# A change to a kernel

A Trainium2 kernel in raw Bass. Each change is traced through the code before it is run; then its result is given, and at the end why.

## The inputs

From the reference program:

~~~python
D_MODEL = 1024
BATCH = 1
SEQ = 1024
DEPTH = 1
N_MIXERS = 3
PLE_DIM = 256
EPS = 1e-6
ATTN_HEADS = 16
ATTN_KV_HEADS = 4
ATTN_HEAD_DIM = 64
WINDOW = 128
ATTN_BLOCK = 128
CONV_WIDTH = 31
SSM_EXPAND = 2
SSM_D_INNER = SSM_EXPAND * D_MODEL
SSM_HEAD_DIM = 64
SSM_HEADS = SSM_D_INNER // SSM_HEAD_DIM
SSM_GROUPS = 8
SSM_STATE = 128
SSM_CONV = 4
SSM_CHUNK = 128
MLP_HIDDEN = 4 * D_MODEL
kernel_name = "hybrid_swa_conformer_ssd_trunk"
~~~

The reference program's inputs, by name, type and shape:

~~~text
x: float32 [1, 1024, 1024]
p: float32 [1, 1, 1024, 256]
mix_norm_g: float32 [1, 1024]
mlp_norm_g: float32 [1, 1024]
ple_norm_g: float32 [1, 1024]
a_wqkv: float32 [1, 1024, 1536]
a_q_norm_g: float32 [1, 64]
a_k_norm_g: float32 [1, 64]
a_sinks: float32 [1, 16]
a_wo: float32 [1, 1024, 1024]
b_w_pw1: float32 [0, 1024, 2048]
b_b_pw1: float32 [0, 2048]
b_w_dw: float32 [0, 31, 1024]
b_b_dw: float32 [0, 1024]
b_ln_g: float32 [0, 1024]
b_ln_b: float32 [0, 1024]
b_w_pw2: float32 [0, 1024, 1024]
b_b_pw2: float32 [0, 1024]
c_w_in: float32 [0, 1024, 6176]
c_w_conv: float32 [0, 4, 4096]
c_b_conv: float32 [0, 4096]
c_dt_bias: float32 [0, 32]
c_A_log: float32 [0, 32]
c_D: float32 [0, 32]
c_norm_g: float32 [0, 2048]
c_w_out: float32 [0, 2048, 1024]
m_w1: float32 [1, 1024, 4096]
m_w2: float32 [1, 4096, 1024]
ple_w_proj: float32 [1, 256, 1024]
ple_w_gate: float32 [1, 1024, 1024]
~~~

## The kernel

This version passes the check below. Parts that the changes do not touch are left out, as marked.

~~~python
from contextlib import ExitStack
import concourse.bass as bass
from concourse import mybir
F32 = mybir.dt.float32
F32R = mybir.dt.float32r
ALU = mybir.AluOpType
ACT = mybir.ActivationFunctionType
AX = mybir.AxisListType
P = 128
BANK = 512
EPS = 1e-6
WO_DVE, WO_POOL = (0, 2, 4, 6), (1, 3, 5, 7)
WARM_UP = 34
HI, LO = 0, 1
PASSES = ((HI, HI), (HI, LO), (LO, HI))
MASKED = -1e30
Q8_HEAD, Q8_TAIL = range(0, 6), range(6, 8)
# ... lines 18 to 24 stand in the diff
            ("z22", (1, 0), (0, 0), ALU.subtract, ((0, 0, ALU.add), (1, 0, ALU.add))),
            ("m1", (0, 0), (1, 1), ALU.add, ((0, 0, ALU.add), (1, 1, ALU.add))),
            ("m6", (0, 0), (0, 1), ALU.add, ((1, 1, ALU.add),)),
            ("m7", (1, 0), (1, 1), ALU.add, ((0, 0, ALU.add),)))
RAW2_WB = (6, 7, 4, 5, 0, 1, 2, 3)
SPILLED = ("z11", "z22", "m1", "m2", "m5", "m6", "m7")
def trunk_layer(nc, x, p, mix_g, mlp_g, ple_g, wqkv, gq, gk, sinks, wo, w1, w2, w_proj, w_gate, out):
    T, D = x.shape
    HD = gq.shape[0]
    H = sinks.shape[0]
    QKV = wqkv.shape[1]
    KV = (QKV // HD - H) // 2
    G = H // KV
    NB = T // P
    KT = D // P
    NG = w1.shape[1] // BANK
    MT = BANK // P
    PT = p.shape[1] // P
    NC = D // BANK
    GROUPS = KV
    assert (KT, NB, G, KV, HD, NG, PT, NC) == (8, 8, 4, 4, 64, 8, 2, 2)
    U_W1 = 12
# ... lines 47 to 56 left out
    with ExitStack() as ctx:
# ... lines 58 to 63 left out
        WA_f = sb("WA_f", [P, 4, 2, 4, BANK], F32, first_wa)
# ... lines 65 to 69 left out
        wo_raw = sb("wo_raw", [P, KT, D], F32)
        RES = sb("RES", [P, NB, D], F32)
# ... lines 72 to 74 left out
        ring = sb("ring", [P, 2, D], F32)
        gain = sb("gain", [P, D], F32)
# ... lines 77 to 108 left out
        xn = sb("xn", [P, D], F32, in_a)
        xb = sb("xb", [P, D], F32, in_a)
# ... lines 111 to 116 left out
        hn = sb("hn", [P, D], F32, in_b)
        only_b = ExitStack()
        xr = sb("xr", [P, D], F32, only_b)
        sb("gap", [P, P // 2], F32, only_b)
        oT = sb("oT", [P, 2, 2, BANK], F32R, only_b)
        only_b.close()
        emb = sb("emb", [P, NB, PT * P], F32, in_b)
        act_buf = sb("act_buf", [P, 2, BANK], F32, in_b)
        in_b.close()
        sig = act_buf
        heads = {"k": kn[:], "q0": qn[:, 0:H // 2 * HD], "q8": qn[:, H // 2 * HD:H * HD]}
        wq_q = WA[:].rearrange("p (s k n) -> p s k n", s=2, k=KT)
        wq_kv = WB[:].rearrange("p (s k n) -> p s k n", s=2, k=KT)
        wo_s = WA[:].rearrange("p (s k n) -> p s k n", s=2, k=KT)
        w1_s = WB[:].rearrange("p (s k n) -> p s k n", s=2, k=KT)
        w2_s = WA[:, 0:8192].rearrange("p (s k n) -> p s k n", s=2, k=MT)
        hid = WA[:, 8192:16384].rearrange("p (s k n) -> p s k n", s=2, k=MT)
        g1_s = WA[:, 0:8192].rearrange("p (s k n) -> p s k n", s=2, k=KT)
        wp_s = WA[:, 8192:12288].rearrange("p (s k n) -> p s k n", s=2, k=PT)
        eT = WA[:, 12288:16384].rearrange("p (s k n) -> p s k n", s=2, k=PT)
        pair = [ctx.enter_context(nc.psum_tensor(f"pair{i}", [P, 2, BANK], F32)) for i in range(4)]
        ps = [pair[i // 2][:, i % 2, :] for i in range(8)]
        a_slot = (slot_ring[:], oT[:].rearrange("p a s n -> p (a s n)").rearrange("p (s k n) -> p s k n", s=2, k=4),
# ... lines 140 to 146 stand in the diff
                 "m1": RES[:, 7, :], "m2": hn[:], "m5": gain[:]}
        z_buf["m6"], z_buf["m7"] = z_buf["z12"], z_buf["z21"]
        def halves(z):
            return z.rearrange("p (m n) -> p m n", m=2)
        def z_of(i):
            th, m = i // MT, i % MT
            return halves(z_buf[f"z{m // 2 + 1}{th + 1}"])[:, m % 2, :]
        def raw_w1(g, h):
            if g % 2 == 1:
                return RES[:, 2 * h:2 * h + 2, :].rearrange("p b (k n) -> p (b k) n", n=BANK)
            return uT_f[:, h, 0:4, BANK:2 * BANK]
        def w1_quadrant(g, khalf, hhalf):
            return raw_w1(g, khalf)[:, :, hhalf * 2 * P:(hhalf + 1) * 2 * P]
# ... lines 160 to 176 stand in the diff
                 act_buf[:].rearrange("p a n -> p (a n)"), hn[:]]
        R2 = len(raw2)
        def landed(n):
            return 16 * (n // R2 + 1) + (16 if n % R2 < len(RAW2_WB) else 0)
        def row_kept(b):
            return 16 * ((U_W1 - b + 7) // 8 + 1)
        units = []
        unit_of = {}
        for t in range(STEPS):
            for what in range(2 if PRODUCTS[t // LAST][2] is None else 3):
                unit_of[t, what] = len(units)
                units.append((t, what))
        sums_of = [t for t in range(STEPS) if PRODUCTS[t // LAST][2] is not None]
        def joined(t):
            return sums_of.index(t) + 1
        def operand(t, which, s):
            k0, n0 = ((0, 1), (0, 0), (1, 1), (1, 0))[t % 4]
            return uT[:, s, 4 * k0 + 2 * which:4 * k0 + 2 * which + 2, n0 * BANK:(n0 + 1) * BANK]
        def unit(t, what):
            return raw2[unit_of[t, what] % R2].rearrange("p (k n) -> p k n", k=2)
        posts = [(j, m, i) for j in range(len(PRODUCTS)) for m in range(4) for i in range(len(PRODUCTS[j][4]))]
# ... lines 198 to 211 left out
        row_moved = [sem(f"row_moved{i}") for i in range(8)]
# ... lines 213 to 264 left out
        wo_half = sem("wo_half")
# ... lines 266 to 270 left out
        hn_ready = sem("hn_ready")
        uT_done = sem("uT_done")
        uT_hi = sem("uT_hi")
        uT_ready = sem("uT_ready")
        z_ready = sem("z_ready")
# ... lines 276 to 281 left out
        z12_part = sem("z12_part")
# ... lines 283 to 286 left out
        a_ready = sem("a_ready")
        prod_done = sem("prod_done")
        z_copied = sem("z_copied")
        z_added = sem("z_added")
        z_clipped = sem("z_clipped")
        zq_ready = sem("zq_ready")
        m_ready = {m: sem(f"{m}_ready") for m in ("m1", "m2", "m5", "m6", "m7")}
# ... lines 294 to 313 left out
        h_kept = nc.dram_tensor("h_kept", [NB, P, D], F32, kind="Internal").ap()
        hid_kept = nc.dram_tensor("hid_kept", [len(SPILLED), LAST, P, D], F32, kind="Internal").ap()
# ... lines 316 to 323 left out
        def split_to(kind, k, s):
            return {"kv": lambda: wq_kv[:, s, 2 * k:2 * k + 2, :],
                    "q0": lambda: wq_q[:, s, 2 * k:2 * k + 2, 0:BANK],
                    "q8": lambda: wq_q[:, s, 2 * k:2 * k + 2, BANK:D],
# ... lines 328 to 338 left out
        def q_heads(X, odd):
            at = 0 if X == "q0" else H // 2
            return slice(at + odd, at + H // 2, 2)
# ... lines 342 to 346 left out
        def _(sp):
# ... lines 348 to 351 left out
            for u in range(U_W1):
# ... lines 353 to 361 left out
                sp.dma_start(RES[:, u % 8, :].rearrange("p (k n) -> p k n", k=2),
                             rows_of(wqkv, u % 4, col, BANK)).then_inc(row_moved[u % 8], 16)
# ... lines 364 to 366 left out
            sp.dma_start(gain[:], mlp_g.partition_broadcast(P)).then_inc(gain_in, 16)
# ... lines 368 to 384 left out
            def spill_h(b):
                sp.wait_ge(h_added, 2 * b + 2)
                sp.dma_start(h_kept[b], RES[:, b, :]).then_inc(row_moved[b], 16)
# ... lines 388 to 392 left out
            def load_w1(g):
                for h in range(2):
                    sp.dma_start(raw_w1(g, h), w1[4 * h * P:4 * (h + 1) * P, g * BANK:(g + 1) * BANK]
                                 .rearrange("(k p) n -> p k n", p=P)).then_inc(w1_in[g % 2], 16)
            def spill(z, g):
                sp.dma_start(hid_kept[SPILLED.index(z), g], z_buf[z]).then_inc(spilled[z], 16)
            sp.wait_ge(hn_ready, 4)
            for b in range(4):
                sp.wait_ge(row_moved[b], row_kept(b))
            load_w1(1)
            sp.wait_ge(z_squared, 2)
            spill("z11", 0)
            sp.wait_ge(z_squared, 8)
            spill("z22", 0)
            sp.wait_ge(z_ready, 8)
            sp.wait_ge(t_sum, 1)
            load_w1(2)
            for m in ("m5", "m1", "m2", "m6", "m7"):
                sp.wait_ge(m_ready[m], 1)
                spill(m, 0)
            for g in range(1, LAST):
# ... lines 414 to 420 stand in the diff
                sp.wait_ge(zq_ready, 4 * (g - 1) + 3)
                spill("z11", g)
                for m in ("m1", "m6", "m5", "m7"):
                    sp.wait_ge(m_ready[m], g + 1)
                    spill(m, g)
            def load_w2(k):
                if k < 2:
                    sp.wait_ge(prod_done, NP)
                else:
                    sp.wait_ge(w_split, U_W2 + k - 1)
                sp.dma_start(ring[:, k % 2, :], w2[LAST * BANK + k * P:LAST * BANK + (k + 1) * P, :]).then_inc(ring_in[k % 2], 16)
            def load_unit(n):
                t, what = units[n]
                left, first, second, how, places = PRODUCTS[t // LAST]
                g = t % LAST
                if n < R2:
                    s, v = ((a_ready, N1), (a_ready, N1), (a_ready, NP - 2), (a_ready, NP - 2), (prod_done, NP - 2),
                            (prod_done, NP - 2), (prod_done, NP - 1), (prod_done, NP - 1), (hid_ready, 1),
                            (prod_done, NP - 3), (prod_done, NP - 3), (spilled["m2"], 16 * LAST))[n]
                    sp.wait_ge(s, v)
                else:
# ... lines 442 to 446 left out
                if what == 0:
                    sp.wait_ge(spilled[left], 16 * (g + 1))
                    src = hid_kept[SPILLED.index(left), g].rearrange("p (k n) -> p k n", k=2)
                else:
                    r, c = first if what == 1 else second
                    at = g * BANK + r * 2 * P
                    src = w2[at:at + 2 * P, c * BANK:(c + 1) * BANK].rearrange("(k p) n -> p k n", p=P)
                sp.dma_start(unit(t, what), src).then_inc(raw2_in[n % R2], 16)
            for n in range(len(units)):
# ... lines 456 to 459 left out
                if units[n] == (7, 1):
                    sp.wait_ge(hid_ready, 4)
                    sp.wait_ge(spilled["m1"], 16 * LAST)
                    sp.wait_ge(spilled["m6"], 16 * LAST)
                    sp.wait_ge(spilled["m7"], 16 * LAST)
                    for b in (4, 5, 6, 7, 0, 1, 2, 3):
                        sp.dma_start(RES[:, b, :], h_kept[b]).then_inc(h_back, 16)
                    sp.wait_ge(spilled["m5"], 16 * LAST)
                    sp.dma_start(gain[:], ple_g.partition_broadcast(P)).then_inc(gain_in, 16)
# ... lines 469 to 484 left out
            for s in range(NB * NC):
                c, b = s // NB, s % NB
                sp.wait_ge(out_ready, s + 1)
                sp.dma_start(out[b * P:(b + 1) * P, c * BANK:(c + 1) * BANK],
                             RES[:, b, c * BANK:(c + 1) * BANK]).then_inc(out_done, 16)
            sp.wait_ge(out_done, 16 * NB * NC)
        @block.gpsimd
        def _(pool):
# ... lines 493 to 498 left out
            def row_norm(squares, var_sem, rstd_sem, b):
                stand(pool, squares, b + 1)
                pool.tensor_scalar(row_var[:], row_ssq[:], 1.0 / D, EPS, ALU.mult, ALU.add).then_inc(var_sem, 1)
# ... lines 502 to 539 left out
            def wo_lo_unit(k):
                pool.wait_ge(wo_hi, k + 1)
                pool.tensor_tensor(wo_s[:, LO, k, :], wo_raw[:, k, :], wo_s[:, HI, k, :].bitcast(F32),
# ... lines 543 to 597 left out
        def _(act):
            def hi_unit(u, kind, k, free=()):
                for s, v in free:
                    wait(act, s, v)
                if isinstance(u, int) and u < U_W1:
                    act.wait_ge(row_moved[u % 8], 16 * (u // 8 + 1))
                    raw = RES[:, u % 8, :]
# ... lines 605 to 607 left out
                dst = split_to(kind, k, HI)
                nc.scalar.activation(dst, shaped(raw, dst), ACT.Copy).then_inc(w_hi, 1)
            def wo_hi_unit(k):
                act.wait_ge(projected["q8"], NB)
                act.wait_ge(wb_in[k], 16)
                nc.scalar.activation(wo_s[:, HI, k, :], wo_raw[:, k, :], ACT.Copy).then_inc(wo_hi, 1)
# ... lines 614 to 617 left out
            def xT_hi_half(b, hf):
                act.wait_ge(xT_done, 2 * b + (1 + hf))
                wait(act, projected["q8"], b)
                nc.scalar.activation(xT[:, HI, 4 * hf:4 * hf + 4, :], tr_bank[hf][:].rearrange("p (k n) -> p k n", k=4),
# ... lines 622 to 643 left out
            def v_hi_part(b):
# ... lines 645 to 648 left out
                nc.scalar.activation(values(1, HI), vnext[:].rearrange("p (v d) -> p v d", v=KV),
                                     ACT.Copy).then_inc(v_hi, 1)
            def k_hi_part(b):
# ... lines 652 to 655 left out
                nc.scalar.activation(kT[:, HI, :, 1, :], ps[6][:].rearrange("p (a n) -> p a n", a=KV),
                                     ACT.Copy, scale=gk_col[:]).then_inc(T_hi["k"], 1)
            def q_hi_part(X, b, odd):
                act.wait_ge(turned[X], b + 1)
                wait(act, scores_ready, 8 * b + (-4 if X == "q0" else 0))
                rows = q_rows(odd, HI)
# ... lines 662 to 672 left out
            def pT_hi_part(t):
                for kt in range(2):
                    act.wait_ge(probs_turned, 2 * t + (1 + kt))
                    wait(act, pv_done, t)
                    nc.scalar.activation(pT[:, HI, kt, :], pT_bank[kt][:], ACT.Copy).then_inc(pT_hi, 1)
            def attention_out(n, j):
# ... lines 679 to 681 left out
                dst = RES[:].rearrange("p b n -> p (b n)")[:, bass.ds(n * D + j * 2 * P, 2 * P)]
# ... lines 683 to 726 left out
            def oT_hi_half(b, hf):
# ... lines 728 to 732 left out
                wait(act, wo_half, 2 * b + (hf - 1))
                src = RES[:].rearrange("p b n -> p (b n)")[:, bass.ds(b * D + hf * BANK, BANK)]
                nc.scalar.activation(oT[:, hf, HI, :], src, ACT.Copy).then_inc(oT_hi, 1)
            act.dma_start(gain[:], mix_g.partition_broadcast(P)).then_inc(gain_in, 16)
# ... lines 737 to 772 left out
            def h_squares(b, summed_sem, base, bb):
                act.wait_ge(attended, NB * GROUPS)
                wait(act, uT_done, 2 * bb)
                stand(act, summed_sem, base + 2 * b + 2)
                src = RES[:].rearrange("p b n -> p (b n)")[:, bass.ds(b * D, D)]
                nc.scalar.activation(hn[:], src, ACT.Square, accum_out=row_ssq[:]).then_inc(h_squared, 1)
            def uT_hi_part(b, bb, banks):
                for hf in range(2):
                    act.wait_ge(pv_done, NB * GROUPS)
                    act.wait_ge(uT_done, 2 * bb + (hf + 1))
                    nc.scalar.activation(uT[:, HI, 4 * hf:4 * hf + 4, bass.ds(b * P, P)],
# ... lines 784 to 787 left out
                    oT_hi_half(b + 1, 0)
                    oT_hi_half(b + 1, 1)
                uT_hi_part(b - 2, b - 2, b_banks(odd))
                h_squares(b - 1, h_added, 0, b - 1)
            h_squares(0, h_added, 0, 0)
            for k in range(2):
                hi_unit(U_W1 + k, "w1", k, [(wo_lo, len(WO_DVE)), (wo_lo_pool, len(WO_POOL))])
            step(2, False)
            with act.Fori(0, (NB - 4) // 2) as i:
                step(2 * i + 3, True)
                step(2 * i + 4, False)
            for k in range(2, 4):
                hi_unit(U_W1 + k, "w1", k)
            step(NB - 1, True, last=True)
            def relu(i):
                act.wait_ge(z_ready, i + 1)
                act.wait_ge(h_added, 2 * NB)
                if i // 2 in (1, 2, 3):
                    b = i // 2 + 3
                    act.wait_ge(row_moved[b], row_kept(b))
                    act.wait_ge(hn_ready, b + 1)
# ... lines 809 to 814 stand in the diff
                if i in (0, 5, 6):
                    act.wait_ge(w1_in[g % 2], 32 * ((g + 1) // 2))
                else:
                    act.wait_ge(a_sum, summed_by(g, i))
                if q == 0:
                    act.wait_ge(w_split, U_W2)
                elif q == 1:
                    act.wait_ge(wo_half, 2 * NB)
                elif q < 4:
                    act.wait_ge(z_ready, 8)
                else:
                    act.wait_ge(prod_done, q - 3)
                nc.scalar.activation(a_slot[q % 4][:, HI], a_source(g, i), ACT.Copy).then_inc(a_hi, 1)
            def take(q):
                g, i = group_of(q)
                if i not in (0, 1, 2, 6):
                    return
                act.wait_ge(prod_done, q + 1)
                y, z = pair[2 if g % 2 == 1 else 3], pair[0]
                if i == 0:
                    act.wait_ge(m_ready["m1"], g)
                    act.wait_ge(m_ready["m5"], g)
                    act.wait_ge(m_ready["m6"], g)
                    act.wait_ge(spilled["z11"], 16 * g)
                    nc.scalar.activation(halves(z_buf["z11"]), y[:], ACT.Copy).then_inc(z_copied, 1)
                if i == 1:
                    act.wait_ge(m_ready["m7"], g)
                    act.wait_ge(spilled["z22"], 16 * g)
                    nc.scalar.activation(halves(z_buf["z22"]), z[:], ACT.Copy).then_inc(z_copied, 1)
                if i == 2:
                    act.wait_ge(spilled["m6"], 16 * g)
                    nc.scalar.activation(halves(z_buf["z12"]), y[:], ACT.Copy).then_inc(z_copied, 1)
                if i == 6:
                    act.wait_ge(spilled["m7"], 16 * g)
                    nc.scalar.activation(halves(z_buf["z21"]), y[:], ACT.Relu).then_inc(z_clipped, 1)
            def op_hi_part(t):
                for which in range(2):
# ... lines 852 to 855 left out
                        act.wait_ge(raw2_in[n % R2], landed(n))
                    if t < 4:
                        act.wait_ge(*((a_ready, N1 * (LAST - 1)), (prod_done, NP - 6), (prod_done, NP - 3),
                                      (prod_done, NP - 1))[t])
                    else:
                        act.wait_ge(step_done, t - 3)
                    nc.scalar.activation(operand(t, which, HI), unit(t, which), ACT.Copy).then_inc(op_hi, 1)
            for i in range(2 * MT):
                if i == 0:
                    act.wait_ge(wo_half, 2 * NB)
                relu(i)
                if i == 0:
                    uT_hi_part(NB - 2, NB - 2, b_banks(False))
                    h_squares(NB - 1, h_added, 0, NB - 1)
                if i == 1:
                    uT_hi_part(NB - 1, NB - 1, b_banks(True))
                if i == 4:
                    t_hi_part(T1)
                if i == 5:
                    t_hi_part(T2)
                if i == 6:
# ... lines 877 to 890 stand in the diff
                    op_hi_part(q - NP + 2)
            take(NP - 1)
            def z_hi_part(n):
                act.wait_ge(prod_done, NP)
                act.wait_ge(zq_ready, 4 * LAST)
                h, th = n % 2, n // 2
                nc.scalar.activation(hid[:, HI, 2 * h:2 * h + 2, th * BANK:(th + 1) * BANK],
                                     halves(z_buf[f"z{h + 1}{th + 1}"]), ACT.Copy).then_inc(hid_hi, 1)
            for t in range(STEPS):
                if t + 2 < STEPS:
                    op_hi_part(t + 2)
                if t < 4:
                    z_hi_part(t)
                elif t < 8:
                    hi_unit(U_W2 + t - 4, "w2", t - 4)
            def uT_hi_part_d(b):
                uT_hi_part(b, NB + b, d_banks(b % 2))
            for a in range(NB):
                if a % 2 == 0:
                    hi_unit(U_GATE0 + a // 2, "w1", a // 2, [(op_ready, 2 * STEPS)])
                if a >= 1:
# ... lines 912 to 922 left out
            for q in range(4):
                act.wait_ge(emb_turned, q + 1)
                act.wait_ge(w2_done, 2 * NB)
                nc.scalar.activation(eT[:, HI, q // 2, (q % 2) * BANK:(q % 2 + 1) * BANK], ps[q][:],
# ... lines 927 to 934 left out
        def _(dve):
            def lo_unit(u, kind, k):
                raw = RES[:, u % 8, :] if isinstance(u, int) and u < U_W1 else ring[:, k % 2, :]
                dst, top = split_to(kind, k, LO), split_to(kind, k, HI)
                dve.wait_ge(w_hi, u + 1)
                nc.vector.tensor_tensor(dst, shaped(raw, dst), top.bitcast(F32), ALU.subtract).then_inc(w_split, 1)
            def x_norm(b):
                dve.wait_ge(x_rstd, b + 1)
                nc.vector.scalar_tensor_tensor(out=xn[:], in0=xb[:], scalar=row_rstd[:], in1=gain[:],
                                               op0=ALU.mult, op1=ALU.mult).then_inc(xn_ready, 1)
            def xT_lo_half(b, hf):
                dve.wait_ge(xT_hi, 2 * b + (1 + hf))
                nc.vector.tensor_tensor(xT[:, LO, 4 * hf:4 * hf + 4, :], tr_bank[hf][:].rearrange("p (k n) -> p k n", k=4),
                                        xT[:, HI, 4 * hf:4 * hf + 4, :].bitcast(F32),
# ... lines 949 to 972 left out
            def k_lo_part(b):
                dve.wait_ge(T_hi["k"], b + 1)
                nc.vector.scalar_tensor_tensor(
                    out=kT[:, LO, :, 1, :], in0=ps[6][:].rearrange("p (a n) -> p a n", a=KV),
                    scalar=gk_col[:], in1=kT[:, HI, :, 1, :].bitcast(F32), op0=ALU.mult,
                    op1=ALU.subtract).then_inc(T_ready["k"], 1)
            def q_lo_part(X, b, odd):
                high, low = q_rows(odd, HI), q_rows(odd, LO)
# ... lines 981 to 985 left out
            def v_lo_part(b):
# ... lines 987 to 989 left out
                nc.vector.tensor_tensor(values(LO), vnext[:].rearrange("p (v d) -> p v d", v=KV),
                                        values(HI).bitcast(F32), ALU.subtract).then_inc(v_ready, 1)
# ... lines 992 to 1020 left out
            def pT_lo_part(t):
                for kt in range(2):
                    dve.wait_ge(pT_hi, 2 * t + (1 + kt))
                    nc.vector.tensor_tensor(pT[:, LO, kt, :], pT_bank[kt][:], pT[:, HI, kt, :].bitcast(F32),
# ... lines 1025 to 1068 left out
            flat = RES[:].rearrange("p b n -> p (b n)")
            def wo_lo_unit(k):
                dve.wait_ge(wo_hi, k + 1)
                nc.vector.tensor_tensor(wo_s[:, LO, k, :], wo_raw[:, k, :], wo_s[:, HI, k, :].bitcast(F32),
                                        ALU.subtract).then_inc(wo_lo, 1)
            def oT_lo_half(b, hf):
                dve.wait_ge(oT_hi, 2 * b + (hf + 1))
                nc.vector.tensor_tensor(oT[:, hf, LO, :], flat[:, bass.ds(b * D + hf * BANK, BANK)],
                                        oT[:, hf, HI, :].bitcast(F32), ALU.subtract).then_inc(oT_ready, 1)
# ... lines 1078 to 1111 left out
            def add_attention(b, odd):
                dve.wait_ge(wo_half, 2 * b + 2)
                dve.wait_ge(xr_in, 16 * b + 16)
                dve.wait_ge(oT_ready, 2 * b + 2)
                for c in range(NC):
                    nc.vector.tensor_tensor(flat[:, bass.ds(b * D + c * BANK, BANK)], ps[2 * odd + c][:],
                                            xr[:, c * BANK:(c + 1) * BANK], ALU.add).then_inc(h_added, 1)
            def h_norm(b, bb, gains):
                dve.wait_ge(gain_in, 16 * gains)
                dve.wait_ge(h_rstd, bb + 1)
                nc.vector.scalar_tensor_tensor(out=hn[:], in0=flat[:, bass.ds(b * D, D)], scalar=row_rstd[:],
                                               in1=gain[:], op0=ALU.mult, op1=ALU.mult).then_inc(hn_ready, 1)
            def uT_lo_part(b, bb, banks):
                for hf in range(2):
                    dve.wait_ge(uT_hi, 2 * bb + (hf + 1))
                    nc.vector.tensor_tensor(uT[:, LO, 4 * hf:4 * hf + 4, bass.ds(b * P, P)],
                                            banks[hf][:].rearrange("p (k n) -> p k n", k=4),
                                            uT[:, HI, 4 * hf:4 * hf + 4, bass.ds(b * P, P)].bitcast(F32),
# ... lines 1130 to 1156 left out
            def t1_first():
                dve.wait_ge(wo_half, 2 * NB)
                dve.wait_ge(uT_ready, 2 * NB)
                nc.vector.tensor_tensor(tsum[T1], u(HI, 0, 1), u(HI, 0, 0), ALU.subtract).then_inc(t_step, 1)
# ... lines 1161 to 1166 left out
            def t2_first():
                dve.wait_ge(t_sum, 1)
                nc.vector.tensor_tensor(tsum[T2], u(HI, 1, 1), tsum[T1], ALU.subtract).then_inc(t_step, 1)
            def t2_second():
                dve.wait_ge(t_step, 3)
                nc.vector.tensor_tensor(tsum[T2], tsum[T2], u(LO, 1, 1), ALU.add).then_inc(t_sum, 1)
            def t3_first():
                dve.wait_ge(t_sum, 2)
                nc.vector.tensor_tensor(tsum[T3], tsum[T2], u(HI, 0, 0), ALU.subtract).then_inc(t_step, 1)
            def t3_second():
                dve.wait_ge(t_step, 5)
                nc.vector.tensor_tensor(tsum[T3], tsum[T3], u(LO, 0, 0), ALU.subtract).then_inc(t_sum, 1)
            def t4_first():
                dve.wait_ge(t_sum, 2)
                nc.vector.tensor_tensor(tsum[T4], u(HI, 1, 0), tsum[T2], ALU.subtract).then_inc(t_step, 1)
            def t4_second():
                dve.wait_ge(t_step, 5)
                nc.vector.tensor_tensor(tsum[T4], tsum[T4], u(LO, 1, 0), ALU.add).then_inc(t_sum, 1)
            def t_lo_part(j):
                dve.wait_ge(t_hi, j + 1)
                nc.vector.tensor_tensor(t_s[:, j, LO], tsum[j], t_s[:, j, HI].bitcast(F32),
                                        ALU.subtract).then_inc(t_ready, 1)
            def a_sum_part(g, i):
                if i not in (1, 2, 3, 4):
                    return
# ... lines 1192 to 1199 stand in the diff
                    add = nc.vector.tensor_tensor(dst, a_source(g, 1), w1_quadrant(g, 0, 0), ALU.subtract)
                if i == 3:
# ... lines 1202 to 1218 stand in the diff
                dve.wait_ge(a_hi, q + 1)
                nc.vector.tensor_tensor(a_slot[q % 4][:, LO], a_source(g, i), a_slot[q % 4][:, HI].bitcast(F32),
                                        ALU.subtract).then_inc(a_ready, 1)
            def join_chains(q):
                g, i = group_of(q)
                name, place = joined_after(q)
                if name is None:
                    return
                dve.wait_ge(prod_done, q + 1)
                y, z, x = pair[2 if g % 2 == 1 else 3], pair[0], pair[1]
                buf = halves(z_buf[name])
                if name == "z21":
# ... lines 1231 to 1237 stand in the diff
                    dve.wait_ge(z12_part, 1)
                nc.vector.tensor_tensor(buf, chain[:], buf, ALU.add).then_inc(z_added, 1)
            def square_joined(q):
                g, i = group_of(q)
                name, place = joined_after(q)
                if name in (None, "z21"):
                    return
                dve.wait_ge(z_added, 3 * (g - 1) + place)
                buf = z_buf[name]
                nc.vector.scalar_tensor_tensor(out=buf, in0=buf, scalar=0.0, in1=buf, op0=ALU.max,
                                               op1=ALU.mult).then_inc(zq_ready, 1)
            def sum_quadrants(m, g):
                x, y, op = {"m1": ("z11", "z22", ALU.add), "m2": ("z12", "z22", ALU.add),
                            "m5": ("z11", "z21", ALU.add), "m6": ("z12", "z11", ALU.subtract),
                            "m7": ("z21", "z22", ALU.subtract)}[m]
# ... lines 1253 to 1263 stand in the diff
                    return
                for what in (1, 2):
                    n = unit_of[t, what]
                    dve.wait_ge(raw2_in[n % R2], landed(n))
                nc.vector.tensor_tensor(unit(t, 1), unit(t, 1), unit(t, 2), PRODUCTS[t // LAST][3]).then_inc(b_joined, 1)
            def op_lo_part(t):
                for which in range(2):
                    dve.wait_ge(op_hi, 2 * t + which + 1)
# ... lines 1272 to 1277 stand in the diff
                    h_norm(NB - 1, NB - 1, 2)
                if i == 1:
                    uT_lo_part(NB - 1, NB - 1, b_banks(True))
                if i == 2:
                    t1_first()
                    t1_second()
                if i == 3:
                    t1_third()
                    t2_first()
                if i == 4:
                    t2_second()
                    t_lo_part(T1)
                if i == 5:
                    early_sums()
# ... lines 1292 to 1327 stand in the diff
                if place == 6 and g < LAST:
                    sum_quadrants("m2", g)
                if place == 0 and q > 0:
                    sum_quadrants("m5", g - 1)
                if place == 1 and q > N1:
                    sum_quadrants("m7", g - 1)
                if q >= NP - 3:
                    join_w2(q - NP + 3)
            join_chains(NP - 1)
            def z_lo_part(n):
                h, th = n % 2, n // 2
                dst, top = (hid[:, s, 2 * h:2 * h + 2, th * BANK:(th + 1) * BANK] for s in (LO, HI))
                dve.wait_ge(hid_hi, n + 1)
                nc.vector.tensor_tensor(dst, halves(z_buf[f"z{h + 1}{th + 1}"]), top.bitcast(F32),
                                        ALU.subtract).then_inc(hid_ready, 1)
            def post(n):
                b, c, op = post_tile(n)
                dve.wait_ge(step_done, (posts[n][0] + 1) * LAST)
                earlier = [x for x in range(n) if post_tile(x)[0:2] == (b, c)]
                if earlier:
                    dve.wait_ge(posted, earlier[-1] + 1)
# ... lines 1349 to 1352 left out
                nc.vector.tensor_tensor(RES[:, b, cols], RES[:, b, cols], bank[:], op).then_inc(posted, 1)
# ... lines 1354 to 1367 left out
            def add_group(b, c):
# ... lines 1369 to 1372 left out
                nc.vector.tensor_tensor(RES[:, b, cols], ps[4 + a % 4][:], RES[:, b, cols],
# ... lines 1374 to 1382 left out
            def add_gated(s):
# ... lines 1384 to 1390 left out
                nc.vector.tensor_tensor(RES[:, b, cols], RES[:, b, cols], sig[:, s % 2, :],
                                        ALU.add).then_inc(out_ready, 1)
            uT_lo_part(NB - 1, 2 * NB - 1, d_banks(True))
            for q in range(4):
                cols = slice((q % 2) * BANK, (q % 2 + 1) * BANK)
                dve.wait_ge(eT_hi, q + 1)
                nc.vector.tensor_tensor(eT[:, LO, q // 2, cols], ps[q][:], eT[:, HI, q // 2, cols].bitcast(F32),
# ... lines 1398 to 1407 left out
        def _(pe):
# ... lines 1409 to 1418 left out
            def project(X, b, first_block=False, kts=range(KT)):
# ... lines 1420 to 1424 left out
                w, at = {"k": (wq_kv, 0), "q0": (wq_q, 0), "q8": (wq_q, BANK)}[X]
                for kt in kts:
                    if first_block and kt % 2 == 0:
                        pe.wait_ge(w_split, 4 * PARTS.index(X) + kt // 2 + 1)
                    for i, (s, m) in enumerate(PASSES):
                        mm = nc.tensor.matmul(proj_bank[X][:], xT[:, s, kt, :], w[:, m, kt, at:at + BANK],
# ... lines 1431 to 1452 left out
            def scores(n, j):
# ... lines 1454 to 1457 left out
                for r in range(G):
                    dst = score_bank[r // 2][:, (r % 2) * 2 * P:(r % 2 + 1) * 2 * P]
                    for m in (HI, LO):
                        mm = nc.tensor.matmul(dst, qT[:, G * j + r, :], kT[:, m, j, :, :].rearrange("p a n -> p (a n)"),
                                              start=(m == HI), stop=(m == LO))
# ... lines 1463 to 1473 left out
            def weigh_values(n, j):
# ... lines 1475 to 1479 left out
                for kt in range(2):
                    for s, m in PASSES:
                        for odd in range(2):
                            at = 2 * HD * j + (0 if odd else HD)
                            mm = nc.tensor.matmul(pv_bank[:, 0:2 * P], vz[:, kt, s, at:at + 2 * HD],
# ... lines 1485 to 1516 left out
            def project_out(b, odd, ks=range(KT)):
# ... lines 1518 to 1523 left out
                for k in ks:
# ... lines 1525 to 1527 left out
                    if isinstance(b, int) and b == 0:
                        if k in WO_DVE:
                            pe.wait_ge(wo_lo, WO_DVE.index(k) + 1)
                        else:
                            pe.wait_ge(wo_lo_pool, WO_POOL.index(k) + 1)
# ... lines 1533 to 1537 left out
                    if k % 4 == 3:
                        mm.then_inc(wo_half, 1)
# ... lines 1540 to 1564 left out
            def turn_h(b, bb, banks):
                pe.wait_ge(hn_ready, bb + 1)
# ... lines 1567 to 1570 left out
                for hf in range(2):
                    for k in range(4):
                        kt = 4 * hf + k
                        mm = nc.tensor.transpose(banks[hf][:, k * P:(k + 1) * P], hn[:, kt * P:(kt + 1) * P], ident[:])
                    mm.then_inc(uT_done, 1)
# ... lines 1576 to 1583 left out
            for i in range(2 * MT):
# ... lines 1585 to 1592 left out
                    pe.wait_ge(uT_ready, 2 * NB)
                wait(pe, z_squared, i - 3)
                for kt in range(KT):
                    for q, (s, r) in enumerate(PASSES):
                        mm = nc.tensor.matmul(ps[i % 4][:], w1_s[:, s, kt, m * P:(m + 1) * P],
                                              uT[:, r, kt, th * BANK:(th + 1) * BANK],
                                              start=(kt == 0 and q == 0), stop=(kt == KT - 1 and q == 2))
                mm.then_inc(z_ready, 1)
                if i == 0:
                    turn_h(NB - 2, NB - 2, b_banks(False))
                if i == 1:
                    turn_h(NB - 1, NB - 1, b_banks(True))
            def right(i):
                return {0: lambda s: u_quadrant(s, 0, 0), 1: lambda s: t_s[:, T1, s], 2: lambda s: t_s[:, T2, s],
                        3: lambda s: u_quadrant(s, 1, 1), 4: lambda s: t_s[:, T3, s],
                        5: lambda s: u_quadrant(s, 1, 0), 6: lambda s: t_s[:, T4, s]}[i]
            def product(q):
                g, i = group_of(q)
                pe.wait_ge(a_ready, q + 1)
                if g == 1 and i in (1, 2, 4, 6):
                    pe.wait_ge(t_ready, {1: 1, 2: 2, 4: 3, 6: 4}[i])
                if i == 0:
# ... lines 1615 to 1632 stand in the diff
                    for k in range(4):
                        for n, (s, r) in enumerate(PASSES):
                            mm = nc.tensor.matmul(chain[:, m, :], a_slot[q % 4][:, s, k, m * P:(m + 1) * P],
                                                  right(i)(r)[:, k, :], start=(opens and k == 0 and n == 0),
                                                  stop=(closes and k == 3 and n == 2), skip_group_check=True)
                mm.then_inc(prod_done, 1)
            for q in range(NP):
                product(q)
            def contract(t):
                j, g = t // LAST, t % LAST
                pe.wait_ge(op_ready, 2 * t + 2)
                if g == 0 and j < 2:
                    pe.wait_ge(z_added, 3 * LAST)
                    pe.wait_ge(zq_ready, 4 * LAST if j == 1 else 4 * (LAST - 1))
                if g == 0 and j >= 2:
                    pe.wait_ge(posted, posts_until(j - 2))
                for m in range(4):
                    for k in range(2):
                        for n, (s, r) in enumerate(PASSES):
                            mm = nc.tensor.matmul(ps[4 * (j % 2) + m][:], operand(t, 0, s)[:, k, m * P:(m + 1) * P],
                                                  operand(t, 1, r)[:, k, :], start=(g == 0 and k == 0 and n == 0),
                                                  stop=(g == LAST - 1 and k == 1 and n == 2), skip_group_check=True)
# ... lines 1655 to 1738 left out
~~~

## The check

Each version is built for the chip and then run in the instruction-level simulator with its race detector on. The run must end, and the outputs must be finite and agree with the reference within bounds. A version can fail by a data race, a semaphore race, a deadlock, NaN or inf, wrong values, a read of memory that it has not written, or a refusal by the build. The simulator fills memory that was never written with NaN and refuses most reads of bytes that still belong to an earlier tile.

## Change 1, to the kernel above

~~~diff
--- before.py
+++ after.py
@@ -18,7 +18,7 @@
 PARTS = ("k", "q0", "q8")
 N1 = 7
 T1, T2, T3, T4 = range(4)
-FIRST_ORDER = (0, 5, 3, 1, 2, 4, 6)
+FIRST_ORDER = (0, 3, 2, 1, 4, 5, 6)
 PRODUCTS = (("m2", (0, 0), None, None, ((1, 0, ALU.add), (1, 1, ALU.subtract))),
             ("m5", (1, 1), None, None, ((0, 0, ALU.subtract), (0, 1, ALU.add))),
             ("z11", (0, 1), (1, 1), ALU.subtract, ((0, 1, ALU.add), (1, 1, ALU.add))),
@@ -140,7 +140,8 @@
                   WB[:, 0:2048].rearrange("p (s k n) -> p s k n", s=2, k=4),
                   WB[:, 2048:4096].rearrange("p (s k n) -> p s k n", s=2, k=4))
         sum_a, sum_b, sum_c = (wo_raw[:, k, :].rearrange("p (k n) -> p k n", k=4) for k in (4, 5, 6))
-        early_s1, early_s2, early_s4 = (z.rearrange("p (k n) -> p k n", k=4) for z in (hn[:], gain[:], RES[:, 7, :]))
+        early_s1, early_s2, early_s4 = (WA_f[:, j, HI].rearrange("p k n -> p (k n)")[:, at:at + D]
+                                        .rearrange("p (k n) -> p k n", k=4) for j, at in ((3, 0), (3, D), (2, 0)))
         tsum = [WA_f[:, j, LO] for j in range(4)]
         t_s = WA[:].rearrange("p (j s k n) -> p j s k n", j=4, s=2, k=4)
         z_buf = {"z11": xr[:], "z21": RES[:, 4, :], "z12": RES[:, 5, :], "z22": RES[:, 6, :],
@@ -160,17 +161,20 @@
         def u_quadrant(s, khalf, thalf):
             return uT[:, s, 4 * khalf:4 * khalf + 4, thalf * BANK:(thalf + 1) * BANK]
         def a_source(g, i):
-            sums = (sum_a, sum_b, early_s4, sum_c) if g == 1 else (sum_a, sum_b, sum_a, sum_b)
+            sums = (early_s1, early_s2, early_s4, sum_c) if g == 1 else (sum_a, sum_b, sum_a, sum_b)
             return {0: lambda: w1_quadrant(g, 0, 0), 1: lambda: sums[0], 2: lambda: sums[1], 3: lambda: sums[2],
                     4: lambda: sums[3], 5: lambda: w1_quadrant(g, 1, 0), 6: lambda: w1_quadrant(g, 1, 1)}[i]()
         def group_of(q):
             return q // N1 + 1, FIRST_ORDER[q] if q < N1 else q % N1
         def summed_by(g, i):
-            return {3: 3, 1: 4, 2: 5, 4: 6}[i] if g == 1 else 4 * (g - 1) + i + 2
+            return 4 * (g - 1) + i
+        def copied_by(g, name):
+            order = ("z11", "z12", "z22") if g == 1 else ("z11", "z22", "z12")
+            return 3 * (g - 1) + order.index(name) + 1
         def joined_after(q):
             g, i = group_of(q)
-            if g == 1:
-                return {5: ("z11", 1), 2: ("z12", 2), 4: ("z22", 3), 6: ("z21", 4)}.get(i, (None, 0))
+            if g == 1 and i in (1, 3):
+                return ("z12", 1) if i == 1 else (None, 0)
             return {3: ("z12", 1), 4: ("z22", 2), 5: ("z11", 3), 6: ("z21", 4)}.get(i, (None, 0))
         raw2 = [wo_raw[:, k, :] for k in RAW2_WB]
         raw2 += [emb[:].rearrange("p b n -> p (b n)")[:, 0:D], emb[:].rearrange("p b n -> p (b n)")[:, D:2 * D],
@@ -414,7 +418,7 @@
                 if g + 2 <= LAST:
                     sp.wait_ge(a_ready, N1 * g)
                     load_w1(g + 2)
-                sp.wait_ge(zq_ready, 4 * (g - 1) + (3 if g == 1 else 2))
+                sp.wait_ge(zq_ready, 4 * (g - 1) + 2)
                 spill("z22", g)
                 sp.wait_ge(m_ready["m2"], g + 1)
                 spill("m2", g)
@@ -809,6 +813,8 @@
                 nc.scalar.activation(z_of(i), ps[i % 4][:], ACT.Relu).then_inc(z_relu, 1)
             def t_hi_part(j):
                 act.wait_ge(t_sum, j + 1)
+                if j in (T3, T4):
+                    act.wait_ge(a_ready, 2 if j == T3 else 4)
                 nc.scalar.activation(t_s[:, j, HI], tsum[j], ACT.Copy).then_inc(t_hi, 1)
             def a_hi_part(q):
                 g, i = group_of(q)
@@ -877,14 +883,14 @@
                     a_hi_part(0)
                     a_hi_part(1)
             for q in range(NP):
+                if q == 2:
+                    t_hi_part(T3)
                 if q < N1:
                     a_hi_part(q + 2)
                 if q > 0:
                     take(q - 1)
                 if N1 <= q < NP - 2:
                     a_hi_part(q + 2)
-                if q == 2:
-                    t_hi_part(T3)
                 if q == 3:
                     t_hi_part(T4)
                 if q >= NP - 2:
@@ -1192,8 +1198,6 @@
                 dst = a_source(g, i)
                 if i == 1:
                     dve.wait_ge(w1_in[g % 2], 32 * ((g + 1) // 2))
-                    if g == 1:
-                        dve.wait_ge(z_ready, 8)
                     add = nc.vector.tensor_tensor(dst, w1_quadrant(g, 0, 1), w1_quadrant(g, 1, 1), ALU.add)
                 if i == 2:
                     dve.wait_ge(a_sum, summed_by(g, 1))
@@ -1202,17 +1206,17 @@
                     dve.wait_ge(a_sum, summed_by(g, 2))
                     add = nc.vector.tensor_tensor(dst, w1_quadrant(g, 1, 0), a_source(g, 2), ALU.subtract)
                 if i == 4:
+                    if g == 1:
+                        dve.wait_ge(z_ready, 8)
                     add = nc.vector.tensor_tensor(dst, w1_quadrant(g, 0, 0), w1_quadrant(g, 0, 1), ALU.subtract)
                 add.then_inc(a_sum, 1)
             def early_sums():
                 dve.wait_ge(w1_in[1], 32)
-                dve.wait_ge(uT_done, 2 * NB)
+                dve.wait_ge(wo_half, 2 * NB)
                 nc.vector.tensor_tensor(early_s1, w1_quadrant(1, 0, 1), w1_quadrant(1, 1, 1), ALU.add).then_inc(a_sum, 1)
                 dve.wait_ge(a_sum, 1)
-                dve.wait_ge(hn_ready, NB)
                 nc.vector.tensor_tensor(early_s2, early_s1, w1_quadrant(1, 0, 0), ALU.subtract).then_inc(a_sum, 1)
                 dve.wait_ge(a_sum, 2)
-                dve.wait_ge(row_moved[7], row_kept(7))
                 nc.vector.tensor_tensor(early_s4, w1_quadrant(1, 1, 0), early_s2, ALU.subtract).then_inc(a_sum, 1)
             def a_lo_part(q):
                 g, i = group_of(q)
@@ -1231,7 +1235,7 @@
                     dve.wait_ge(z_clipped, g)
                     nc.vector.tensor_tensor(buf, y[:], buf, ALU.mult).then_inc(zq_ready, 1)
                     return
-                dve.wait_ge(z_copied, 3 * (g - 1) + {"z11": 1, "z22": 2, "z12": 3}[name])
+                dve.wait_ge(z_copied, copied_by(g, name))
                 chain = {"z12": z, "z22": y, "z11": x}[name]
                 if g == 1 and name == "z12":
                     nc.vector.tensor_tensor(buf, pair[3][:], buf, ALU.add).then_inc(z12_part, 1)
@@ -1253,11 +1257,15 @@
                 if g == 0:
                     dve.wait_ge(z_squared, 8)
                 else:
-                    dve.wait_ge(zq_ready, 4 * (g - 1) + {"m2": 3 if g == 1 else 2, "m1": 3, "m6": 3, "m5": 4, "m7": 4}[m])
+                    dve.wait_ge(zq_ready, 4 * (g - 1) + {"m2": 2, "m1": 3, "m6": 3, "m5": 4, "m7": 4}[m])
                     if m in ("m1", "m2", "m5"):
                         dve.wait_ge(spilled[m], 16 * g)
                 if g == 0 and m == "m1":
-                    dve.wait_ge(a_ready, 3)
+                    dve.wait_ge(row_moved[7], row_kept(7))
+                if g == 0 and m == "m2":
+                    dve.wait_ge(uT_done, 2 * NB)
+                if g == 0 and m == "m5":
+                    dve.wait_ge(hn_ready, NB)
                 nc.vector.tensor_tensor(z_buf[m], z_buf[x], z_buf[y], op).then_inc(m_ready[m], 1)
             def join_w2(t):
                 if PRODUCTS[t // LAST][2] is None:
@@ -1272,6 +1280,10 @@
                     nc.vector.tensor_tensor(operand(t, which, LO), unit(t, which), operand(t, which, HI).bitcast(F32),
                                             ALU.subtract).then_inc(op_ready, 1)
             for i in range(2 * MT):
+                if i == 6:
+                    t4_first()
+                if i == 7:
+                    t3_first()
                 square(i)
                 if i == 0:
                     uT_lo_part(NB - 2, NB - 2, b_banks(False))
@@ -1292,36 +1304,37 @@
                 if i == 6:
                     a_lo_part(0)
                     a_lo_part(1)
-                    t4_first()
                 if i == 7:
-                    t3_first()
                     t_lo_part(T2)
             for q in range(NP):
                 g, place = q // N1 + 1, q % N1
-                if q > 0:
+                if q > 0 and q != 4:
                     join_chains(q - 1)
+                if q == 2:
+                    t_lo_part(T3)
+                if q == 5:
+                    t_lo_part(T4)
                 if q + 2 < NP:
                     a_lo_part(q + 2)
+                if q == 4:
+                    join_chains(3)
                 if q >= NP - 2:
                     op_lo_part(q - NP + 2)
                 if q == 0:
-                    a_sum_part(1, 1)
-                    a_sum_part(1, 2)
                     for m in ("m5", "m1", "m2", "m6"):
                         sum_quadrants(m, 0)
                 if q == 1:
                     t3_second()
-                    t4_second()
                     a_sum_part(1, 4)
-                if q == 2:
-                    t_lo_part(T3)
                     sum_quadrants("m7", 0)
                 if q == 3:
-                    t_lo_part(T4)
+                    t4_second()
                 if place == 0 and q > 0:
                     sum_quadrants("m1", g - 1)
                     sum_quadrants("m6", g - 1)
-                if q > 0:
+                if q == 5:
+                    square_joined(3)
+                if q > 0 and q != 4:
                     square_joined(q - 1)
                 if N1 <= q + 3 < NP:
                     a_sum_part(*group_of(q + 3))
@@ -1615,18 +1628,18 @@
                     if g == 1:
                         pe.wait_ge(uT_ready, 2 * NB)
                     if g == 2:
-                        pe.wait_ge(z_added, 2)
+                        pe.wait_ge(z_added, 1)
                     wait(pe, zq_ready, 4 * (g - 2))
                 if i in (1, 5) and g == 1:
                     pe.wait_ge(z_squared, 8)
                 if i == 1:
                     wait(pe, z_added, 3 * (g - 2) + (2 if g == 2 else 1))
                 if i in (2, 4) or (i == 3 and g > 1):
-                    pe.wait_ge(z_copied, 3 * (g - 1) + i - 1)
+                    pe.wait_ge(z_copied, copied_by(g, {2: "z11", 3: "z22", 4: "z12"}[i]))
                 if i == 5:
                     wait(pe, z_added, 3 * (g - 2) + 3)
                 if i == 6:
-                    pe.wait_ge(z_added, 3 * (g - 1) + (3 if g == 1 else 2))
+                    pe.wait_ge(z_added, 3 * (g - 1) + 2)
                 chain = {1: pair[0], 3: pair[3] if g == 1 else pair[0], 5: pair[1]}.get(i, pair[2 if g % 2 == 1 else 3])
                 opens, closes = i in (0, 1, 5) or (g == 1 and i == 3), i in (3, 5, 6) or (g == 1 and i == 1)
                 for m in range(2):
~~~

### Trace

**1. Hunks.**
- H1: `FIRST_ORDER` becomes (0,3,2,1,4,5,6).
- H2: `early_s1`, `early_s2`, `early_s4` move from `hn`, `gain`, `RES[:,7]` to `WA_f[:,3,HI]` (two halves) and the first half of `WA_f[:,2,HI]`.
- H3: `a_source` for g=1 reads the early sums; `summed_by` = 4(g-1)+i; new `copied_by`; `joined_after` for g=1.
- H4: SP spills z22 at `zq_ready` 4(g-1)+2.
- H5: `t_hi_part` T3/T4 wait on `a_ready` 2/4.
- H6: `t_hi_part(T3)` moves to the top of ACT trip q=2.
- H7, H8: the `z_ready` 8 wait moves to i==4; `early_sums` waits on `wo_half` and loses three waits.
- H9: `join_chains` uses `copied_by`.
- H10: `sum_quadrants` waits for m1, m2, m5 at g=0.
- H11, H12: DVE order of t3/t4 parts, joins and squares; `a_sum_part(1,1)` and `(1,2)` dropped.
- H13: PE waits on `z_added` and `z_copied`.

**2. Counts.** For g=1, q0..q6 give i = 0,3,2,1,4,5,6.
- `a_sum`: the early sums give 1,2,3 (i=1,2,3) and `a_sum_part(1,4)` gives 4. g=2 starts at 5, matching 4(g-1)+i.
- `z_copied`: take(0) is z11 (1), take(2) is z12 (2), take(3) is z22 (3), matching `copied_by`.
- `z_added`: join(3) z12 (1), join(4) z22 (2), join(5) z11 (3).
- `zq_ready`: `square_joined(3)` then `(4)` at q=5, z11 at q=6, z21 at q=7, giving 1,2,3,4. H4 and H10 use these values.

**3. PSUM chains, g=1.**
- pair[2]: q0 opens it. q2 waits `z_copied` 1, so z11 is taken first. q4 waits 2 (z12 taken). q6 waits `z_added` 2, after join(4) read it.
- pair[3] is written at q1 and read in join(3), after `prod_done` 4.
- pair[0] is written at q3 after `z_squared` 8. ACT take(3) reads it and DVE join(3) reads it too. Can both touch that bank at once? join(3) waits `z_copied` 2 only, which is take(2). take(3) waits `prod_done` 4, as join(3) does. Issue order decides, so step 4 follows it.

**4. Order at q=4.** DVE runs `a_lo_part(6)` before `join_chains(3)`. It waits `a_hi` 7. On ACT, trip q=4 issues `a_hi_part(6)` and then `take(3)`, because `if q < N1: a_hi_part(q + 2)` precedes `take(q - 1)`. So `a_hi` 7 does not cover take(3).

Both engines are then released at nearly the same point. ACT copies pair[0] into z22. DVE runs `a_lo_part(6)`, the pair[3] add, the `z12_part` wait, and then reads `chain` = `z` = pair[0].

In the old order, z12 joined at i=2 and waited `z_copied` 3, with z22 as copy 2, so the two reads were ordered. Now join(3) waits copy 2 and take(3) is copy 3. No printed wait orders them.

The Trainium skill, "PSUM — Partial Sum Buffer", states that two engines on one bank × quadrant collide, reads against reads included. This is a candidate bank conflict. It consists of two reads with no write, and whether the race detector flags read against read is not stated.

**5. T3/T4 progress.**
- `t4_first` at i=6 waits `t_sum` 2, given by `t2_second` at i=4.
- `t_step`: `t2_second` waits 3, so t4_first gives 4 and t3_first gives 5.
- `t3_second` at q=1 gives `t_sum` 3, and `t4_second` at q=3 gives 4. Both wait `t_step` 5, which is met.
- ACT q=2: `t_hi_part(T3)` needs `t_sum` 3 and `a_ready` 2. DVE reaches q=1 through a_lo(2) (a_hi(2) waits `z_ready` 8 and `a_sum` 2) and a_lo(3) (`a_sum` 1). Neither depends on T3.
- ACT q=3: a_hi(5) waits `prod_done` 2, take(2) waits `prod_done` 3, then T4 needs `t_sum` 4. DVE q=3 runs a_lo(5) and then t4_second.
- PE q4 needs `t_ready` 3, from DVE q=2. PE q6 needs 4, from DVE q=5, after join(4).
- `t_ready` order stays T1, T2, T3, T4. No cycle appears.

**6. Lifetime of the early buffers.**
- `t_s[:,T3,HI]` overwrites `early_s4`. Its readers are a_hi(1) and a_lo(1), closed by `a_ready` 2.
- `t_s[:,T4,HI]` overwrites s1 and s2. Their readers a_lo(2) and a_lo(3) are closed by `a_ready` 4. The DVE reads inside `early_sums` are covered by a_hi(1)'s wait on `a_sum` 3.
- WA previously held `wo_s`, whose PE reads end at `wo_half` 2·NB, the new wait.
- `tsum` uses the LO halves, disjoint from these. Each early sum is written before it is read.

**7. Aliased names.** The early sums are written as F32 through `WA_f`, and the matmul reads the same bytes later as F32R through `t_s`, after ACT rewrites them. The passing `tsum` is the LO half of the same alias, rewritten by `t_lo_part`. The declarations of `WA` and `WA_f` are left out. The printed lines show each name written before it is read.

**8. Waits removed from `early_sums`.**
- m1 (`RES[:,7]`) now waits `row_moved[7]`. Its other earlier reader is h_norm(7).
- m5 runs first in the loop and waits `hn_ready` NB, so that read is complete before m1 is issued. The same wait covers `gain`.
- m2 (`hn`) waits `uT_done` 2·NB, covering the transposes.
- `sum_c` keeps `z_ready` 8.

**9. `sum_a` and `sum_b`.** Their first writes are now in g=2: `a_sum_part(2,1)` at q=5, after join(4) has waited `prod_done` 5. That follows `z_ready` 8 on PE, so earlier users are done.

**10. z buffers at g=1.**
- take(2) overwrites z12 after `spilled["m6"]`. `m_ready["m6"]` follows m2 in DVE order, and m6's spill follows the SP wait on m2.
- take(3) overwrites z22 after `m_ready["m7"]` 1, issued at DVE q=1, and after `spilled["z22"]`. The m1 and m2 reads are covered by take(0)'s wait on m1 and take(2)'s spill wait.
- SP's m7 spill waits only on DVE q=1, so nothing blocks there.

**11. g=2 waits.**
- i=0 writes pair[3], read in join(3). `z_added` 1 covers it through `z12_part`.
- i=1 writes pair[0] and waits `z_added` 2. That is join(4), which waited `z_copied` 3, so take(3) and join(3) are both done.
- i=5 waits `z_added` 3 for pair[1].
- `a_sum_part(2,i)` runs at q=5..8, ahead of a_hi(8..11). The last group uses the unchanged formulas.

**12. Weighing.** Counts, progress and SBUF lifetimes close on printed lines. One item stays open: pair[0] is read by ACT take(3) and by DVE join(3) with nothing between them. The placement of `join_chains(3)` after `a_lo_part(6)` does not order them, since ACT issues take(3) after a_hi(6). In g≥2 the passing code orders this pair through `z_copied` 3 for z12. The check names a PSUM bank conflict between unordered accesses as a race, and the lost ordering is visible on the printed lines. The forecast is a race on the pair[0] banks. The uncertainty is whether two reads are flagged.

Verdict before the run: it fails with a data race (chance of passing: 42 in 100).

### Result

The version failed with a data race.

~~~text
PsumBankConflict: PSUM bank conflict (core 0): DVE READ(pair0) and the earlier Activation READ(pair0) both use PSUM bank 0, partitions 0-31, and nothing orders them: the earlier instruction is Activation instruction #416 and engine DVE is only synchronized with Activation instructions through #415.
Prior Instruction I-1726 : ACT Activation wait:S[z22_spilled]>=16 out=[dt.float32@RES_set+6144:[[8192, 128], [1, 1024]]] in=[dt.float32@pair0_set:[[1024, 128], [1, 1024]], 0, 1, 0] func=ActivationFunctionType.Copy  update:S[z_copied]++1
Current Instruction I-3367 : DVE TensorTensor wait:S[z12_part]>=1 out=[dt.float32@RES_set+5120:[[8192, 128], [1, 1024]]] in=[dt.float32@pair0_set:[[1024, 128], [1, 1024]], dt.float32@RES_set+5120:[[8192, 128], [1, 1024]]] op=AluOpType.add  update:S[z_added]++1
~~~

## Trying a fix

Step 4 found this fault: ACT #416 (I-1726) is `take(3)`, `z_copied` 3, and DVE I-3367 is the second add of `join_chains(3)`, ordered only through #415. That add must wait for copy 3; the preceding pair[3] add does not need it.

~~~diff
--- before.py
+++ after.py
@@ -1241,4 +1241,5 @@
                     nc.vector.tensor_tensor(buf, pair[3][:], buf, ALU.add).then_inc(z12_part, 1)
                     dve.wait_ge(z12_part, 1)
+                    dve.wait_ge(z_copied, copied_by(g, "z22"))
                 nc.vector.tensor_tensor(buf, chain[:], buf, ALU.add).then_inc(z_added, 1)
             def square_joined(q):
~~~

`copied_by(1, "z22")` is 3, so the second read of pair[0] follows ACT's. `take(3)` needs `prod_done` 4, `m_ready["m7"]` 1 and the first z22 spill, none of which depends on `join_chains(3)`, so no cycle appears. The other joins either wait for the copy from their bank or read a bank that ACT does not read. A fault hidden behind the first one, such as an overlap on `WA`, remains the main risk. Chance of passing: 84 in 100.

The patched version passed the check.

The pass confirms the cure: DVE's second add now follows ACT's copy of `pair[0]`, in the simulator and not on a chip. It gives up only running that add beside the copy.

"must wait for copy 3" is too strong: issuing `take(3)` before `a_hi_part(6)` would also order the reads. "wait for the copy from their bank" fails for z22 at g≥2: PE's i=4 wait on `z_copied` orders that join.

## Why change 1 failed

The deciding rule comes from the Trainium skill, "PSUM — Partial Sum Buffer": two engines must not access one bank × quadrant at once, even when both only read. Before the change the z12 join's wait covered the earlier z22 copy; the new `FIRST_ORDER` swapped the copies. That page says overlapping reads on a chip raise `PSUM_COLLISION` and mostly return wrong data, so a chip would be harmed whenever these overlap (not run).

The trace in hindsight. Steps 3 and 4 decided it. The message settles the doubt in steps 4 and 12: a read against a read is flagged.

Step 12 has one false number. It says g≥2 is ordered "through `z_copied` 3 for z12"; the wait is 3(g-1)+3, which is 6 at g=2. Step 12 also says that the check names a PSUM bank conflict as a race; the printed check lists "a data race" but names no bank conflict, and only the result shows that the conflict counts as one.

Step 5's `t_step` count was inferred from `t2_second`'s wait, since `t1_second` and `t1_third` are left out. Step 7 is wrong that the declaration of `WA_f` is left out: it is printed, and only those of `WA` and of `first_wa` are not. Step 8 calls `h_norm(7)` the other earlier reader of `RES[:,7]`, but ACT's `h_squares` reads it too. Step 11 says that the last group uses unchanged formulas, but `summed_by` changed for every group, to the count that step 2 checks. The patched version keeps those lines and passes in the simulator.

To carry over. When a change reorders products or PSUM evacuations, list every access by PE, ACT and DVE to each bank × quadrant. Recompute whether a wait, or a chain of waits and program order, still orders each two accesses by different engines, even when both only read.
